# A change to a kernel

A Trainium2 kernel in Tile. Each change is traced through the code before it is run; then its result is given, and at the end why.

## The inputs

From the reference program:

~~~python
D_MODEL = 1024
BATCH = 1
SEQ = 256
DEPTH = 2
DEC_BATCH = 8
DEC_SEQ = 8
PAST_LEN = 2048
PAGE_SIZE = 128
GLA_HEADS = 4
GLA_DK = D_MODEL // 8
GLA_DV = D_MODEL // 4
GLA_GATE_RANK = 16
GLA_GATE_NORM = 16.0
GLA_CHUNK = 64
RWKV_HEAD = 64
RWKV_HEADS = D_MODEL // RWKV_HEAD
RWKV_WIDTH = RWKV_HEADS * RWKV_HEAD
RWKV_DECAY_LORA = 64
RWKV_A_LORA = 64
RWKV_G_LORA = 128
RWKV_GN_EPS = 64e-5
LRU_WIDTH = D_MODEL
LRU_BLOCKS = 8
LRU_BLOCK = LRU_WIDTH // LRU_BLOCKS
LRU_C = 8.0
CONV_W = 4
SSD_INNER = D_MODEL
SSD_HEADDIM = 64
SSD_HEADS = SSD_INNER // SSD_HEADDIM
SSD_GROUPS = 2
SSD_STATE = 128
SSD_CHUNK = 64
SSD_CONV_CH = SSD_INNER + 2 * SSD_GROUPS * SSD_STATE
D_FF = -(-8 * D_MODEL // (3 * 256)) * 256
NORM_EPS = 1e-6
GLA_COLS = 2 * GLA_HEADS * GLA_DK + 2 * GLA_HEADS * GLA_DV + GLA_GATE_RANK
RWKV_COLS = 3 * RWKV_WIDTH + RWKV_DECAY_LORA + RWKV_A_LORA + RWKV_G_LORA
IN0 = GLA_COLS + RWKV_COLS
MIX0 = GLA_HEADS * GLA_DV + RWKV_WIDTH
~~~

The reference program's inputs, by name, type and shape:

~~~text
x_prompt: float32 [1, 256, 1024]
x_sample: float32 [8, 8, 1024]
state_gla: float32 [8, 4, 128, 256]
state_rwkv: float32 [8, 16, 64, 64]
state_rwkv_shift: float32 [8, 3328]
state_lru: float32 [8, 1024]
state_lru_conv: float32 [8, 3, 1024]
state_ssd: float32 [8, 16, 64, 128]
state_ssd_conv: float32 [8, 3, 1536]
w_in0: float32 [1024, 6416]
gla_w_a2: float32 [16, 512]
gla_b_a: float32 [512]
gla_g_norm: float32 [256]
rwkv_mu: float32 [3328]
rwkv_w0: float32 [1024]
rwkv_w2: float32 [64, 1024]
rwkv_a0: float32 [1024]
rwkv_a2: float32 [64, 1024]
rwkv_g2: float32 [128, 1024]
rwkv_k_k: float32 [1024]
rwkv_k_a: float32 [1024]
rwkv_r_k: float32 [16, 64]
rwkv_ln_w: float32 [1024]
rwkv_ln_b: float32 [1024]
w_out0: float32 [2048, 1024]
w_in1: float32 [1024, 4624]
lru_conv_w: float32 [4, 1024]
lru_conv_b: float32 [1024]
lru_w_r: float32 [8, 128, 128]
lru_b_r: float32 [8, 128]
lru_w_i: float32 [8, 128, 128]
lru_b_i: float32 [8, 128]
lru_lambda: float32 [1024]
ssd_conv_w: float32 [4, 1536]
ssd_conv_b: float32 [1536]
ssd_dt_bias: float32 [16]
ssd_a_log: float32 [16]
ssd_d: float32 [16]
ssd_norm_w: float32 [1024]
w_out1: float32 [2048, 1024]
g_mix: float32 [2, 1024]
g_ffn: float32 [2, 1024]
w_ffn_gate: float32 [2, 1024, 2816]
w_ffn_up: float32 [2, 1024, 2816]
w_ffn_down: float32 [2, 2816, 1024]
g_final: float32 [1024]
~~~

## The kernel

This version passes the check below. Parts that the changes do not touch are left out, as marked.

~~~python
import math
from contextlib import ExitStack
import concourse.bass as bass
import concourse.tile as tile
from concourse import mybir
from concourse._compat import with_exitstack
from concourse.masks import make_identity
F32 = mybir.dt.float32
F32R = mybir.dt.float32r
I32 = mybir.dt.int32
AF = mybir.ActivationFunctionType
OP = mybir.AluOpType
AX = mybir.AxisListType
PSUM = bass.MemoryType.PSUM
P = 128
D = 1024
KD = 8
NP_ = 256
NS = 64
NT = 320
NB = 8
DFF = 2816
KF = DFF // P
R0 = 3088
GAMMA = math.exp(-0.5)
LNEXP = "natural_log_exp_and_others"
class Net:
    def __init__(self, ctx, tc, A, O):
        self.ctx, self.tc, self.nc, self.A, self.O = ctx, tc, tc.nc, A, O
        self.n = 0
        self.cst = ctx.enter_context(tc.tile_pool(name="cst", bufs=1))
        self.wp = ctx.enter_context(tc.tile_pool(name="wp", bufs=1))
        self.xp = ctx.enter_context(tc.tile_pool(name="xp", bufs=1))
        self.sp = ctx.enter_context(tc.tile_pool(name="sp", bufs=1))
        self.ps = ctx.enter_context(tc.tile_pool(name="ps", bufs=1, space=PSUM))
        self.dr = ctx.enter_context(tc.tile_pool(name="dr", bufs=1, space=bass.MemoryType.DRAM))
        self.NSP = 8
        self.wide, self.turn, self.nlo = False, 0, 0
        self.dq = self.nc.sync
        self.NACC, self.NMX, self.NBX = self.PS
    def nm(self, s):
        self.n += 1
        return f"{s}_{self.n}"
    def t(self, pool, shape, tag, bufs=1, dt=F32):
        bufs = self.BUFS.get(tag, bufs)
        return pool.tile(list(shape), dt, name=self.nm(tag), tag=tag, bufs=bufs)
    def acc(self):
        self.turn += 1
        return self.bx() if self.wide and self.turn % 5 in (1, 3) else self.t(self.ps, [P, 512], "acc", self.NACC)
    def mx(self):
        return self.t(self.ps, [P, 512], "mx", self.NMX)
    def bx(self):
        return self.t(self.ps, [P, 512], "bx", self.NBX) if self.NBX else self.mx()
    def traced(self):
        return self.nc.cur_bb.bb.instructions
    def after(self, start, ins):
        for i in self.traced()[start:]:
            if i.engine is not None:
                self.tc.add_manual_dep(i, ins.name, mybir.DependencyInfo(
                    mybir.DependencyClass.NoSync, mybir.DependencyReason.DATA), reason="order of the stages")
    def tables(self, name):
        t = self.traced()
        ins = next(i for i in reversed(t) if i.engine == mybir.EngineType.Activation)
        start = len(t)
        self.nc.scalar.preload_act_table_set(name)
        self.after(start, ins)
    def act(self, out, in_, f, scale=1.0, bias=None):
        if bias is None:
            self.nc.scalar.activation(out, in_, f, scale=scale)
        else:
            self.nc.scalar.activation(out, in_, f, scale=scale, bias=bias)
    def tt(self, out, a, b, op, eng=None):
        (eng or self.nc.vector).tensor_tensor(out, a, b, op=op)
    def stt(self, out, a, s, b, op0, op1):
        self.nc.vector.scalar_tensor_tensor(out, a, s, b, op0=op0, op1=op1)
    def mm(self, out, l, r, start=True, stop=True):
        self.nc.tensor.matmul(out, l, r, start=start, stop=stop)
    def tr(self, out, in_):
        k = in_.shape[0]
        self.nc.tensor.transpose(out, in_, self.ident[:k, :k])
    def sel(self, ap, pattern, base, cm, fill=0.0, op=None):
        self.nc.gpsimd.affine_select(out=ap, in_=ap, pattern=pattern, compare_op=op or OP.is_ge,
                                     fill=fill, base=base, channel_multiplier=cm)
    def consts(self):
        nc, c = self.nc, self.cst
        self.ident = self.t(c, [P, P], "ident")
        make_identity(nc, self.ident)
        self.one = self.t(c, [P, 1], "one")
        nc.gpsimd.memset(self.one, 1.0)
        self.ones = self.t(c, [P, P], "ones")
        nc.gpsimd.memset(self.ones, 1.0)
        self.eps = {}
        for v in (1e-6, 1e-5, 64e-5):
            e = self.t(c, [P, 1], f"eps{len(self.eps)}")
            nc.gpsimd.memset(e, v)
            self.eps[v] = e
    def rows_in(self, out, rows):
        ps = self.mx()
        n = rows.shape[0]
        for r0 in range(0, n, P):
            k = min(P, n - r0)
            s = self.t(self.cst, [P, P], "rows", 3)
            self.dq.dma_start(out=s[:k], in_=rows[r0:r0 + k])
            self.tr(ps[:, r0:r0 + k], s[:k])
        self.nc.vector.tensor_copy(out, ps[:, :n])
    def rows_out(self, cols, *dst):
        n = cols.shape[1]
        for r0 in range(0, n, P):
            k = min(P, n - r0)
            ps = self.mx()
            self.tr(ps[:k, :P], cols[:, r0:r0 + k])
            s = self.t(self.cst, [P, P], "rows", 3)
            self.nc.vector.tensor_copy(s[:k], ps[:k, :P])
            for c0, rows in dst:
                lo, hi = max(r0, c0), min(r0 + k, c0 + rows.shape[0])
                if lo < hi:
                    self.dq.dma_start(out=rows[lo - c0:hi - c0], in_=s[lo - r0:hi - r0])
    def params(self, pool, tag, specs, dq=None):
        nc = self.nc
        rows = sum(s[2] for s in specs)
        raw = self.t(self.cst, [P, P], "rows", 3)
        at, r = {}, 0
        for name, ap, n in specs:
            (dq or self.dq).dma_start(out=raw[r:r + n, :], in_=ap)
            at[name] = (r, n)
            r += n
        ps = self.mx()
        self.tr(ps[:, :rows], raw[:rows, :])
        col = self.t(pool, [P, rows], tag + "c")
        nc.vector.tensor_copy(col, ps[:, :rows])
        return {k: col[:, a:a + n] for k, (a, n) in at.items()}
    def split(self, src, pool=False):
        s = self.t(self.sp, [P, 2, NT], "sp", self.NSP, F32R)
        self.act(s[:, 0, :], src, AF.Copy)
        self.tt(s[:, 1, :], src, s[:, 0, :].bitcast(F32), OP.subtract, self.nc.gpsimd if pool else None)
        return s
    def wraw(self, w, r0, nk, c0, nc_):
        raw = self.t(self.wp, [P, 8, P], "wraw", 3)
        self.nc.sync.dma_start(out=raw[:, :nk, :nc_],
                               in_=w[r0:r0 + nk * P, c0:c0 + nc_].rearrange("(k p) c -> p k c", p=P))
        return raw
    def wload(self, w, r0, nk, c0, nc_):
        raw = self.early.pop(0) if self.early else self.wraw(w, r0, nk, c0, nc_)
        res = []
        for k0 in range(0, nk, 4):
            n = min(4, nk - k0)
            hi, lo = (self.t(self.wp, [P, 4, P], t, 5, F32R)[:, :n, :nc_] for t in ("whi", "wlo"))
            r = raw[:, k0:k0 + n, :nc_]
            self.act(hi, r, AF.Copy)
            self.nlo += 1
            self.tt(lo, r, hi.bitcast(F32), OP.subtract, self.nc.gpsimd if not self.wide and self.nlo % self.PLO == 0 else None)
            res += [(hi[:, k], lo[:, k]) for k in range(n)]
        return res
    def lin(self, acc, w, r0, xs, c0, nc_=P, start=True, stop=True):
        n = len(xs)
        for k0 in range(0, n, 8):
            nk = min(8, n - k0)
            for k, (hi, lo) in enumerate(self.wload(w, r0 + k0 * P, nk, c0, nc_)):
                x = xs[k0 + k]
                a = start and k0 + k == 0
                z = stop and k0 + k == n - 1
                o = acc[:nc_, :NT]
                self.mm(o, hi, x[:, 0, :], a, False)
                self.mm(o, hi, x[:, 1, :], False, False)
                self.mm(o, lo, x[:, 0, :], False, z)
    def rstd(self, sq, n, eps, out):
        ps = self.mx()
        for i, s in enumerate(sq):
            self.mm(ps[:, :NT], self.ones, s, i == 0, i == len(sq) - 1)
        self.act(out, ps[:, :NT], AF.Ln, 1.0 / n, self.eps[eps])
        self.act(out, out, AF.Exp, -0.5)
    def sumsq(self, x, c, tmp, eng=None, tables=LNEXP):
        if c == 0:
            self.sq = []
        self.sq.append(tmp())
        self.act(self.sq[-1], x[:, c, :], AF.Square)
        if 0 < c < KD - 1:
            q = self.sq.pop()
            self.tt(self.sq[0], self.sq[0], q, OP.add, eng or self.nc.gpsimd)
        if c == KD - 2 and tables:
            self.tables(tables)
    def norm_r(self, sq=None):
        r = self.t(self.cst, [P, NT], "nr")
        self.rstd(sq or self.sq, D, 1e-6, r)
        return r
    def norm(self, tmp, x, g, r, room, first, when):
# ... lines 187 to 196 left out
        h.sq, h.when = sq, when
        h.r, h.src, h.g = r, x, g
        return h
    def proj(self, h, w, c0, n=P):
        a = self.acc()
        if h.first == 0:
            self.lin(a, w, 0, h.x, c0, n)
            return a[:n, :NT]
        h.first -= 1
        h.calls += 1
        self.lin(a, w, 0, h.raw, c0, n)
        if h.r is None:
            h.r = self.norm_r(h.sq)
        t = h.tmp()[:n]
        self.tt(t, a[:n, :NT], h.r[:n], OP.mult)
        if h.calls == h.when:
            h.x = []
            for c in range(KD):
                y = self.t(self.sp, [P, NT], "hy", 2)
                self.stt(y, h.src[:, c, :], h.g[:, c:c + 1], h.r, OP.mult, OP.mult)
                h.x.append(self.split(y, c % 3 == 2 and not self.wide))
        return t
    def new_x(self):
        return self.t(self.xp, [P, KD, NT], "x")
    def load_x(self, pool):
        nc, A = self.nc, self.A
        self.x = self.new_x()
        raws = []
        self.early = []
        for hf in range(2):
            for g, (src, n) in enumerate(((A['x_prompt'][0, 0:128, :], 128), (A['x_prompt'][0, 128:256, :], 128),
                                          (A['x_sample'].rearrange("b t d -> (b t) d"), 64))):
                r = self.t(pool, [P, 512], f"xin{g}", 2)
                nc.sync.dma_start(out=r[:n, :], in_=src[:, hf * 512:hf * 512 + 512])
                raws.append((r, n))
            self.early.append(self.wraw(A['w_in0'], 0, 8, R0 + 3072 + hf * P, P))
        return raws
    def turn_x(self, raws):
        for c in range(KD):
            ps = self.acc()
            for g in range(3):
                r, n = raws[c // 4 * 3 + g]
                self.tr(ps[:, g * P:g * P + n], r[:n, c % 4 * P:(c % 4 + 1) * P])
            self.nc.vector.tensor_copy(self.x[:, c, :], ps[:, :NT])
    def ffn(self, layer, g, r, last=None, aside=None):
        nc, A = self.nc, self.A
        wg, wu, wd = (A[n][layer] for n in ('w_ffn_gate', 'w_ffn_up', 'w_ffn_down'))
        with self.tc.tile_pool(name=f"ffn{layer}", bufs=1, reuse_waits="tile") as p:
# ... lines 245 to 247 left out
            for m in range(KF):
# ... lines 249 to 257 left out
                hid.append(z)
                if m == 5 and aside:
                    aside(p)
            if last is not None:
                f = self.final(p, last)
            for m in range(KD):
                ad = self.acc()
                self.lin(ad, wd, 0, hid, m * P)
                if last is not None and m:
                    f.chunk(m - 1)
                self.tt(self.x[:, m, :], self.x[:, m, :], ad[:, :NT], OP.add)
# ... lines 269 to 293 left out
    def final(self, p, g):
# ... lines 295 to 299 left out
        def chunk(c):
            y = self.t(p, [P, NT], "fy", 2)
            self.act(y, self.x[:, c, :], AF.Copy, g[:, c:c + 1])
            z = f.z = self.mx()
            for i, (c0, _) in enumerate(cols):
                self.tr(z[:, i * P:(i + 1) * P], y[:, c0:c0 + P])
            if c < KD - 1:
                nc.vector.tensor_copy(o[:, :, c * P:(c + 1) * P], z[:, :384].rearrange("p (i v) -> p i v", i=3))
# ... lines 308 to 327 left out
        return f
    def masks0(self, pool):
        nc = self.nc
        mp = self.t(pool, [P, 2, 64], "mkp")
# ... lines 332 to 362 left out
        nc.gpsimd.memset(self.rst[:, NP_::8], 0.0)
    def mix_shift(self, acc, ch, dst):
        nc = self.nc
        m = self.prev[ch % 2]
        self.act(dst, acc, AF.Copy, self.omu[:, ch:ch + 1])
        self.act(m[:, 1:NT], acc[:, 0:NT - 1], AF.Copy, self.p0['mu'][:, ch:ch + 1])
        nc.vector.tensor_copy(self.shg[:, :, ch], acc[:, 255:NT:8])
        nc.gpsimd.tensor_copy(m[:, NP_::8], self.shT[:, :, ch])
        self.tt(dst, dst, m, OP.add, nc.gpsimd)
    def layer0(self):
        nc, A, O, tc = self.nc, self.A, self.O, self.tc
        with ExitStack() as cx:
            self.l0 = p = cx.enter_context(tc.tile_pool(name="l0", bufs=1, reuse_waits="tile"))
            self.m0 = cx.enter_context(tc.tile_pool(name="m0", bufs=1, reuse_waits="tile"))
# ... lines 377 to 404 left out
            W = A['w_in0']
# ... lines 406 to 416 left out
            G = self.gla_front(h, W)
# ... lines 418 to 433 left out
    def shift_out(self):
        v = lambda o: o.rearrange("b (c p) -> (b c) p", p=P)
        self.rows_out(self.shg.rearrange("p j c -> p (j c)"), (0, v(self.O[4])), (26, v(self.O[11])))
    PS = 3, 3, 2
    NG0, NGO = 7, 4
    PLO = 99999
    BUFS = {'AR': 2}
    def f1(self, role, bufs=1):
        return self.t(self.m0, [P, NT], role, bufs)
    def vp(self):
        return self.t(self.m0, [P, 384], "vp", 2)
    def b2(self):
        return self.t(self.m0, [P, 512], "b2", 4)
# ... lines 447 to 476 left out
    def rwkv_back(self, q):
        self.rwkv_sample(q)
        self.rwkv_inverse(q)
        self.rwkv_prompt(q)
        return self.rwkv_norm(q)
    def rwkv_pair(self, q, m, i, h, W, kr, kn):
# ... lines 483 to 486 left out
        vp = self.vp()
        nc.gpsimd.memset(vp[:, 0:64], 0.0)
        v = vp[:, 64:384]
        for dst, ch in ((r, m), (v, 16 + m)):
            self.mix_shift(self.proj(h, W, R0 + ch * P), ch, dst)
        cs = slice(m * P, (m + 1) * P)
        wa = self.t(self.m0, [P, P], "wl", 2)
# ... lines 494 to 513 left out
        kk = self.f1("kk")
        self.stt(kk, kr, col('k_k'), kn, OP.mult, OP.mult)
        BK = self.t(self.m0, [P, 640], "BK", 2).rearrange("p (c a t) -> p c a t", c=5, a=2)
# ... lines 517 to 560 left out
                        q.SV[64:128, i, c, hh * 64:hh * 64 + 64])
        self.act(q.BV[:, i, :, :], z[:, :NT].rearrange("p (c v) -> p c v", c=5), AF.Copy)
    def solve(self, U, X, tmp, n):
        nc = self.nc
        r = U.shape[0]
        nc.gpsimd.memset(X, 0.0)
        Xf = X.rearrange("p a b -> p (a b)")
        nc.gpsimd.memset(Xf[:, 0::n + 1], 1.0)
        for i in range(n - 2, -1, -1):
            k = n - 1 - i
            t3 = tmp[:, :k * k].rearrange("p (c j) -> p c j", j=k)
            self.tt(t3, X[:, i + 1:, i + 1:].rearrange("p j c -> p c j"),
                    U[:, i, i + 1:].unsqueeze(1).to_broadcast([r, k, k]), OP.mult)
            nc.vector.tensor_reduce(X[:, i, i + 1:], t3, axis=AX.X, op=OP.add, negate=True)
    def rwkv_inverse_s(self, q):
        nc = self.nc
        usd = self.t(self.dr, [2, 2, 64, 8], "usd", 2)
        xsd = self.t(self.dr, [2, 2, 64, 8], "xsd", 2)
        t = self.t(self.m0, [P, 320], "ti", 1)
        us, U, X, xr, T = (t[:64, 0:32], t[:32, 64:128], t[:32, 128:192], t[:, 192:208], t[:32, 256:320])
        nc.vector.tensor_reduce(us.rearrange("p (g t) -> p g t", t=8),
                                q.GS[0:64].rearrange("p m h (b t) -> p (m h) t b", t=8), axis=AX.X, op=OP.add)
        self.dq.dma_start(out=usd.rearrange("m h s t -> s (m h) t"), in_=us.rearrange("p (g t) -> p g t", t=8))
        self.dq.dma_start(out=U, in_=usd.rearrange("m h (b s) t -> (m h b) (s t)", s=8))
        v = lambda x: x.rearrange("p (s t) -> p s t", t=8)
        self.solve(v(U), v(X), T, 8)
        self.dq.dma_start(out=xsd.rearrange("m h (b s) t -> (m h b) (s t)", s=8), in_=X)
        x3 = xr.rearrange("p (m t) -> p m t", m=2)
        for hh in range(2):
            self.dq.dma_start(out=x3[hh * 64:hh * 64 + 64], in_=xsd[:, hh].rearrange("m s t -> s m t"))
        q.Ts = self.t(self.m0, [P, 2, 64], "rts", 1)
        for m in range(2):
            self.tt(q.Ts[:, m, :].rearrange("p (b t) -> p b t", t=8),
                    x3[:, m, :].unsqueeze(1).to_broadcast([P, 8, 8]),
                    self.mkb.unsqueeze(2).to_broadcast([P, 8, 8]), OP.mult)
    def rwkv_inverse(self, q):
        nc = self.nc
        U = self.t(self.m0, [P, 32, 32], "U", 1)
        X = self.t(self.m0, [P, 32, 8], "X", 1)
        T = self.t(self.m0, [P, 512], "T", 1)
# ... lines 601 to 616 left out
        XT = U.rearrange("p t s -> p (t s)")[:, :256].rearrange("p (t g) -> p t g", g=32)
        nc.vector.transpose(XT, X.rearrange("p s t -> p t s"))
        q.Tt = Tt = self.t(self.m0, [P, 2, 4, 64], "Tt", 1)
        for a in range(2):
            for b in range(2):
                src = XT[a * 64 + b * 32:a * 64 + b * 32 + 32].rearrange("p t (b g h) -> p h g b t", b=2, h=2)
                for hh in range(2):
                    o = hh * 64 + b * 32
                    c = b * 32 + a * 16
                    d = Tt[o:o + 32].rearrange("p m c t -> p (m c) t")[:, :, c:c + 16]
                    d = d.rearrange("p g (b t) -> p g b t", b=2)
                    (nc.gpsimd if hh else nc.vector).tensor_copy(d, src[:, hh])
        for hh in range(2):
            nc.gpsimd.memset(Tt[hh * 64 + 32:hh * 64 + 64, :, :, 0:32], 0.0)
# ... lines 631 to 652 left out
    def rwkv_sa(self, q, c, R):
        pair = [self.bx(), self.bx()]
        for m in range(2):
            for hh in range(2):
                hs = slice(hh * 64, hh * 64 + 64)
                self.mm(pair[hh][0:64, m * 64:m * 64 + 64], (q.Tt[hs, m, c, :] if c < 4 else q.Ts[hs, m, :]),
                        R[hs, m, :])
        for hh in range(2):
            hs, z = slice(hh * 64, hh * 64 + 64), pair[hh]
            self.act(q.SV[0:64, :, c, hs], z[0:64, :128].rearrange("p (m k) -> p m k", m=2), AF.Copy, -1.0)
    def rwkv_y(self, q, c, S):
        z = self.bx()
        for m in range(2):
            for hh in range(2):
                hs = slice(hh * 64, hh * 64 + 64)
                if S is not None:
                    self.mm(z[hs, m * 64:m * 64 + 64], S[hs, m, :], q.AR[hs, m, c, 1, :], m == 0, False)
        for m in range(2):
            for hh in range(2):
                hs = slice(hh * 64, hh * 64 + 64)
                self.mm(z[hs, m * 64:m * 64 + 64], q.SV[:, m, c, hs], q.G[:, m, c, hh, :], S is None and m == 0, m == 1)
        return z[:, :128].rearrange("p (m t) -> p m t", m=2)
    def rwkv_prompt(self, q):
        nc = self.nc
        S = None
        for c in range(4):
            R = q.BV[:, :, c, :]
            if c:
# ... lines 681 to 685 left out
                R = self.t(self.m0, [P, 2, 64], "rw", 2)
# ... lines 687 to 704 left out
            S = Sn
# ... lines 706 to 712 left out
    def rwkv_sample(self, q):
# ... lines 714 to 716 left out
        for m in range(2):
# ... lines 718 to 730 left out
            ST.append(s)
            for b in range(NB):
                for hh in range(2):
                    hs = slice(hh * 64, hh * 64 + 64)
                    self.mm(z[hs, m * P + b * 16:m * P + b * 16 + 16], s[hs, b, :],
                            q.AR[hs, m, 4, :, b * 8:b * 8 + 8])
        zz = z[:, :256].rearrange("p (m b a t) -> p m b a t", m=2, b=NB, a=2)
        RT = self.t(self.m0, [P, 2, 64], "rw", 2)
        Yz = self.t(self.m0, [P, 2, 64], "ryz", 1)
# ... lines 740 to 747 left out
        R = self.t(self.m0, [P, 2, 64], "rw", 2)
# ... lines 749 to 752 left out
        for m in range(2):
            z, xs = self.bx(), []
            for hh in range(2):
                hs = slice(hh * 64, hh * 64 + 64)
                x = self.b2().rearrange("p (b v) -> p b v", v=64)
                self.tt(x, q.SV[:, m, 4, hs].unsqueeze(1).to_broadcast([P, NB, 64]),
                        self.mkb.unsqueeze(2).to_broadcast([P, NB, 64]), OP.mult, None if hh else nc.gpsimd)
                xs.append(x)
            for hh in range(2):
# ... lines 762 to 764 left out
            self.tt(s, z.rearrange("p (b v) -> p b v", v=64), s, OP.add)
            self.tt(s, s, q.wc[:, m, 4:12].unsqueeze(2).to_broadcast([P, NB, 64]), OP.mult)
            y = self.bx()
            for bq in range(4):
# ... lines 769 to 777 left out
    def rwkv_norm(self, q):
        nc, p0 = self.nc, self.p0
        yc, sq = (self.t(self.m0, [P, 2, NT], "fn", 2) for _ in range(2))
        for i in range(2):
            Y = q.BV[:, i].rearrange("p c t -> p (c t)")
# ... lines 783 to 803 left out
            self.tt(bv, y, z[:, :NT], OP.mult)
            res.append(bv)
        return res
    def masks_gla(self, pool):
        nc = self.nc
        f = self.g1_()
        nc.gpsimd.memset(f, 1.0)
        pr = f[:, 0:NP_].rearrange("p (g c t) -> p g c t", g=2, c=2)
        self.sel(pr, [[0, 2], [64, 2], [1, 64]], 0, -1)
        self.sel(pr, [[0, 2], [-64, 2], [0, 64]], 0, 1)
        sm = f[:, NP_:NT].rearrange("p (b t) -> p b t", t=8)
        self.sel(sm, [[8, 8], [1, 8]], 0, -1)
        self.sel(sm, [[-8, 8], [0, 8]], 0, 1)
        self.mkg = self.t(pool, [P, NT], "mkg", 1, I32)
        nc.vector.tensor_copy(self.mkg, f)
        self.PT = [self.t(pool, [P, NT], f"PT{i}") for i in range(2)]
        for t in self.PT:
            nc.gpsimd.memset(t, 0.0)
        self.identR = self.t(pool, [P, P], "idr", 1, F32R)
        nc.vector.tensor_copy(self.identR, self.ident)
    def stack(self, src, first):
        t = self.g1_(F32R)
        v = t[:, :256].rearrange("p (b a t) -> p b a t", b=NB, a=4)
        hi, lo = (v[:, :, 0::2], v[:, :, 1::2]) if first else (v[:, :, 0:2], v[:, :, 2:4])
        s = src[:, NP_:NT].rearrange("p (b t) -> p b t", t=8)
        for a in range(2):
            self.act(hi[:, :, a], s, AF.Copy)
        for a in range(2):
            self.tt(lo[:, :, a], s, hi[:, :, 0].bitcast(F32), OP.subtract)
        return t
    def g1_(self, dt=F32):
        return self.t(self.m0, [P, NT], "gg", self.NG0, dt)
    def gla_front(self, h, W):
        nc, A, O, p0 = self.nc, self.A, self.O, self.p0
        self.masks_gla(self.l0)
        hgn = self.t(self.l0, [P, 2], "hgn")
        nc.vector.tensor_scalar(hgn, p0['g_n'], 0.5, None, op0=OP.mult)
        a2, al = self.t(self.m0, [P, 512], "S0", 4)[:16], self.g1_()[:16]
        self.dq.dma_start(out=a2, in_=A['gla_w_a2'])
        self.act(al, self.proj(h, W, 2048, 16), AF.Copy)
        b = self.t(self.m0, [P, 4, NT], "gb")
        M = [self.g1_() for _ in range(4)]
# ... lines 846 to 856 left out
            self.tt(M[i], M[i], b[:, i], OP.subtract)
            nc.vector.tensor_tensor_scan(b[:, i], self.rst, M[i], 0.0, op0=OP.mult, op1=OP.add)
        return b, hgn
    def gla_head(self, i, G, h, W):
        nc, A, O = self.nc, self.A, self.O
        b, hgn = G
        b = b[:, i]
        E1, E2, E3 = self.g1_(), self.g1_(), self.g1_()
        self.act(E1, b, AF.Exp, 1.0 / 16)
        self.act(E2, b, AF.Exp, -1.0 / 16)
        for lo, hi, n, l in ((0, NP_, 4, 64), (NP_, NT, NB, 8)):
            x = b[:, lo:hi].rearrange("p (c t) -> p c t", t=l)
            self.tt(E3[:, lo:hi].rearrange("p (c t) -> p c t", t=l), x[:, :, l - 1:l].to_broadcast([P, n, l]), x,
                    OP.subtract, nc.gpsimd)
        self.act(E3, E3, AF.Exp, 1.0 / 16)
        qd, kd, kc = self.g1_(), self.g1_(), self.g1_()
        a = self.proj(h, W, i * P)
        self.stt(qd, a, P ** -0.5, E1, OP.mult, OP.mult)
        a = self.proj(h, W, 512 + i * P)
        self.tt(kd, a, E2, OP.mult)
        self.tt(kc, a, E3, OP.mult)
        z = self.mx()
        for g in range(2):
            self.mm(z[:, g * P:(g + 1) * P], kd[:, g * P:(g + 1) * P], qd[:, g * P:(g + 1) * P])
        self.mm(z[:64, NP_:NT], kd[:, NP_:NT], qd[:, NP_:NT])
        PT = self.PT[i % 2]
        nc.vector.copy_predicated(PT[:, :NP_], self.mkg[:, :NP_], z[:, :NP_])
        nc.vector.copy_predicated(PT[:64, NP_:NT], self.mkg[:64, NP_:NT], z[:64, NP_:NT])
        v = []
        for j in range(2):
            t = self.g1_()
            self.act(t, self.proj(h, W, 1024 + i * 256 + j * P), AF.Copy)
            v.append(t)
        vt = self.t(self.m0, [P, 512], "gvt", 1).rearrange("p (g v) -> p g v", g=2)
        vs = self.g1_()[:, :256]
        kt = self.t(self.m0, [P, 256], "gkt", 1).rearrange("p (g k) -> p g k", g=2)
        z = self.mx()
# ... lines 894 to 903 left out
        self.act(kt, z[:, :256].rearrange("p (g k) -> p g k", g=2), AF.Copy)
        ks, ys = self.stack(kc, True), [self.stack(x, False) for x in v]
        zk = self.t(self.ps, [P, 512], "mx", self.NMX, F32R)
        zv = self.t(self.ps, [P, 512], "mx", self.NMX, F32R)
        for g in range(2):
            nc.tensor.transpose(zk[:, g * P:(g + 1) * P], ks[:, g * P:(g + 1) * P], self.identR)
            for j in range(2):
                nc.tensor.transpose(zv[:, g * 256 + j * P:g * 256 + j * P + P], ys[j][:, g * P:(g + 1) * P],
                                    self.identR)
        kst = self.g1_(F32R)[:, :256].rearrange("p (g k) -> p g k", g=2)
        vst = self.t(self.m0, [P, 512], "gvs", 1, F32R).rearrange("p (g v) -> p g v", g=2)
        self.act(kst, zk[:, :256].rearrange("p (g k) -> p g k", g=2), AF.Copy)
        self.act(vst, zv.rearrange("p (g v) -> p g v", g=2), AF.Copy)
        S = [None]
        for c in range(4):
# ... lines 919 to 923 left out
            z = pair[c % 2]
            Sn = self.g1_()[:, :256]
            if c:
                self.stt(Sn, S[-1], E1[:, c * 64 + 63:c * 64 + 64], z[:, :256], OP.mult, OP.add)
            else:
                self.act(Sn, z[:, :256], AF.Copy)
            S.append(Sn)
        self.dq.dma_start(out=O[2][0, i], in_=S[4])
        o = [self.t(self.m0, [P, NT], "go", self.NGO) for _ in range(2)]
        Z = [self.mx(), self.mx()]
        for j in range(2):
            js = slice(j * P, (j + 1) * P)
            for g in range(2):
                self.mm(Z[j][:, g * P:(g + 1) * P], vt[:, g, js], PT[:, g * P:(g + 1) * P], g == 0, False)
            self.mm(Z[j][:, NP_:NT], vs[:64, js], PT[:64, NP_:NT], False, False)
            for c in range(1, 4):
                self.mm(Z[j][:, c * 64:c * 64 + 64], S[c][:, js], qd[:, c * 64:c * 64 + 64], False, False)
        sd = A['state_gla'].rearrange("(g b) h k v -> b h k g v", b=4)
        so = O[9].rearrange("(g b) h k v -> b h k g v", b=4)
        Ss = []
        for b4 in range(4):
            S0 = self.t(self.m0, [P, 512], "S0", 4).rearrange("p (g v) -> p g v", g=2)
            self.dq.dma_start(out=S0, in_=sd[b4, i])
            Ss.append(S0)
            for g in range(2):
                c0 = NP_ + (g * 4 + b4) * 8
                for j in range(2):
                    self.mm(Z[j][:, c0:c0 + 8], S0[:, g, j * P:(j + 1) * P], qd[:, c0:c0 + 8], False,
                            b4 == 3 and g == 1)
        sq = [self.g1_(), self.g1_()]
        for j in range(2):
            self.act(sq[j], Z[j][:, :NT], AF.Square)
        for j in range(2):
            self.act(o[j], Z[j][:, :NT], AF.Copy)
        for half in range(2):
            pair = [self.mx(), self.mx()]
            for g in range(2):
                for x in range(2):
                    r = slice(64 * half + 32 * x, 64 * half + 32 * x + 32)
                    self.mm(pair[x][:, g * 256:(g + 1) * 256], kst[r, g, :], vst[r, g, :])
            for x in range(2):
                b4 = 2 * half + x
                S0 = Ss[b4]
                for g in range(2):
                    e = NP_ + 8 * (g * 4 + b4) + 7
                    self.stt(S0[:, g, :], S0[:, g, :], E1[:, e:e + 1], pair[x][:, g * 256:(g + 1) * 256], OP.mult, OP.add)
                self.dq.dma_start(out=so[b4, i], in_=S0)
        r = self.g1_()
        if 'g' in self.TB:
            self.tables(LNEXP)
        self.rstd(sq, 256, 1e-5, r)
        res = []
        for j in range(2):
            t = o[j]
            a = self.proj(h, W, 2064 + i * 256 + j * P)
            th = self.g1_()
            self.act(th, a, AF.Tanh, 0.5)
            self.stt(th, th, 1.0, a, OP.add, OP.mult)
# ... lines 982 to 984 left out
        return res
    def softplus(self, pool, out, u):
        nc = self.nc
        r, n = u.shape
        e, z, q = (pool(r, n) for k in "ezq")
        self.act(e, u, AF.Abs)
        self.act(e, e, AF.Exp, -1.0)
# ... lines 992 to 1000 left out
        self.stt(out, q, 2.0, z, OP.mult, OP.add)
    def masks1(self, pool):
        nc = self.nc
        self.mk1p, self.mk1s = self.t(pool, [P, 64], "mk1p"), self.t(pool, [64, 64], "mk1s")
        nc.gpsimd.memset(self.mk1p, 1.0)
        nc.gpsimd.memset(self.mk1s, 1.0)
        for b in (0, 64):
            self.sel(self.mk1p[b:b + 64], [[1, 64]], 0, -1)
        self.sel(self.mk1s, [[1, 64]], 0, -1)
        self.sel(self.mk1s.rearrange("p (b t) -> p b t", t=8), [[-8, 8], [0, 8]], 0, 1)
        self.last = []
        for r in (63, 127):
            t = self.t(pool, [P, P], f"last{r}")
            nc.gpsimd.memset(t, 1.0)
            self.sel(t, [[0, P]], -r, 1)
            self.sel(t, [[0, P]], r, -1)
            self.last.append(t)
        m = self.t(pool, [P, 4], "mk32")
        nc.gpsimd.memset(m, 1.0)
        self.sel(m, [[-32, 4]], 0, 1)
        self.sel(m, [[32, 4]], 31, -1)
        self.mk32 = m
        self.rs16 = self.t(pool, [16, NT], "rs16")
        nc.gpsimd.memset(self.rs16, 1.0)
        nc.gpsimd.memset(self.rs16[:, 0:NP_:64], 0.0)
        nc.gpsimd.memset(self.rs16[:, NP_::8], 0.0)
        self.idr1 = self.t(pool, [P, P], "idr1", 1, F32R)
        nc.vector.tensor_copy(self.idr1, self.ident)
    def g1(self, dt=F32):
        return self.t(self.m1, [P, NT], "g1", self.NG1, dt)
    LS, LM, CP, LC = 0, 0, 0, 0
    TB = 'n'
    CE_, NXP = 0, 3
    XC0, XCF, XC1 = 1, 3, 3
    ORD = 's04B'
    NG1, NS4, L1F, FF = 10, 13, 4, 4
    def s4(self):
        return self.t(self.m1, [P, 1024], "s4", self.NS4)
    def conv(self, acc, ch, n, w, b, st, out):
        nc = self.nc
        E = self.CE_ and nc.gpsimd or nc.vector
        tap = lambda j: w[:, j * n + ch:j * n + ch + 1]
        v = lambda t, m: t.rearrange("p (b j c) -> p b j c", j=3, c=n)[:, :, :, ch]
        x, y = (self.t(self.m1, [P, 347], k, self.NXP) for k in ("cx", "cy"))
        xs, ys = (t[:, 259:].rearrange("p (b t) -> p b t", t=11) for t in (x, y))
        E.memset(x[:, 0:3], 0.0)
# ... lines 1047 to 1049 left out
        after = v(st[1], 9)
# ... lines 1051 to 1057 left out
    def conv_states(self, state, n, tag):
        st = self.t(self.l1, [P, 24 * n], tag + "i")
        self.rows_in(st, state.rearrange("b j (c p) -> (b j c) p", p=P))
        return st, self.t(self.l1, [P, 27 * n], tag + "o")
    def conv_out(self, st, n, prompt, sample):
        r = lambda o: o.rearrange("b j (c p) -> (b j c) p", p=P)
        self.rows_out(st[1], (0, r(sample)), (24 * n, r(prompt)))
    def layer1_prep(self, _):
# ... lines 1066 to 1078 left out
        self.hbr, self.hbi = (self.t(p, [P, 8], n) for n in ("hbr", "hbi"))
        for dst, n in ((self.hbr, 'br'), (self.hbi, 'bi')):
            nc.vector.tensor_scalar(dst, p1[n], 0.5, None, op0=OP.mult)
        nl, pl = self.t(p, [P, 8], "nl"), self.t(p, [P, 8], "pl")
        with tc.tile_pool(name="spl", bufs=1, reuse_waits="tile") as q:
# ... lines 1084 to 1102 left out
    def layer1(self, r):
        nc, A, O, tc = self.nc, self.A, self.O, self.tc
        with ExitStack() as cx:
            self.m1 = cx.enter_context(tc.tile_pool(name="m1", bufs=1, reuse_waits="tile"))
# ... lines 1107 to 1110 left out
            W = A['w_in1']
# ... lines 1112 to 1126 left out
    def lru_front(self, n0, h, W):
        nc, A, p1 = self.nc, self.A, self.p1
        E = self.t(self.m1, [P, 4, NT], "lre", 1)
# ... lines 1130 to 1168 left out
    def lru_gate(self, n, hs, h, W):
        x, s = self.g1(), self.g1()
        self.act(x, self.proj(h, W, n * P), AF.Copy)
        self.act(s, x, AF.Square)
        self.stt(s, s, 1.0 / 0.044715, x, OP.add, OP.mult)
        self.act(s, s, AF.Tanh, 0.044715 * math.sqrt(2.0 / math.pi))
        self.stt(s, s, 1.0, x, OP.add, OP.mult)
        self.stt(hs, s, 0.5, hs, OP.mult, OP.mult)
    def layer1_states(self, _):
        O = self.O
        self.conv_out(self.lpad, 8, O[6], O[13])
        self.conv_out(self.spad, 12, O[8], O[15])
        v = lambda o: o.rearrange("b (n p) -> (b n) p", p=P)
        self.rows_out(self.lsg.rearrange("p j n -> p (j n)"), (0, v(O[5])), (8, v(O[12])))
    def ssd_dt(self, h, W):
# ... lines 1184 to 1186 left out
        R = self.t(pl, [96, NT], "R3")
# ... lines 1188 to 1191 left out
        ps = self.mx()
# ... lines 1193 to 1199 left out
        ps = self.mx()
# ... lines 1201 to 1236 left out
        ps = self.mx()
        for g, n in ((0, P), (1, P), (2, 64)):
            self.tr(ps[:n, g * 96:g * 96 + 96], R[:, g * P:g * P + n])
        TK = self.t(pl, [P, 3, 96], "TK")
        nc.vector.tensor_copy(TK[:, 0:2], ps[:, :192].rearrange("p (g c) -> p g c", g=2))
        nc.vector.tensor_copy(TK[:64, 2], ps[:64, 192:288])
        ps = self.mx()
# ... lines 1244 to 1247 left out
        for x, tk, r in ((q.L[0], TK[:, 0, 32:48], P), (q.L[1], TK[:, 1, 32:48], P), (q.Ls, TK[:64, 2, 32:48], 64)):
            self.tt(x, x, tk.unsqueeze(2).to_broadcast([r, 16, 64]), OP.subtract, self.LS and nc.gpsimd)
            (nc.gpsimd if self.LM else nc.vector).tensor_scalar(x, x, 0.0, None, op0=OP.min)
            self.act(x, x, AF.Exp)
        q.TK, q.dec = TK, dec
        return q
    def ssd_front(self, q, h, W):
        nc, A, O, p1 = self.nc, self.A, self.O, self.p1
        pl, TK, dec = self.m1, q.TK, q.dec
        def silu(ch, pool, tag, bufs):
            a = self.proj(h, W, 3072 + ch * P)
            y = self.g1()
            self.conv(a, ch, 12, p1['sw'], p1['sb'], self.spad, y)
            t = self.g1()
            self.act(t, y, AF.Tanh)
            o = self.t(pool, [P, NT], tag, bufs)
            self.stt(o, t, 1.0, y, OP.add, OP.mult)
            return o
        B, q.C = [], []
        for gr in range(2):
            B.append(silu(8 + gr, pl, "bc", 4))
            q.C.append(silu(10 + gr, pl, "bc", 4))
        for gr in range(2):
            z = self.mx()
            for c in range(4):
                o = slice((c % 2) * 64, (c % 2) * 64 + 64)
                t = slice(c * 64, c * 64 + 64)
                self.mm(z[o, (c // 2) * 64:(c // 2) * 64 + 64], B[gr][:, t], q.C[gr][:, t])
            self.mm(z[0:64, 128:192], B[gr][:, NP_:], q.C[gr][:, NP_:])
            cb = self.g1()
            hs = slice(gr * 8, gr * 8 + 8)
            for g in range(2):
                self.tt(cb[:, g * 64:g * 64 + 64], z[:, g * 64:g * 64 + 64], self.mk1p, OP.mult)
                self.tt(q.L[g][:, hs], q.L[g][:, hs], cb[:, g * 64:g * 64 + 64].unsqueeze(1).to_broadcast([P, 8, 64]),
                        OP.mult, self.LC and nc.gpsimd)
            self.tt(cb[:64, 128:192], z[:64, 128:192], self.mk1s, OP.mult)
            self.tt(q.Ls[:, hs], q.Ls[:, hs], cb[:64, 128:192].unsqueeze(1).to_broadcast([64, 8, 64]), OP.mult,
                    self.LC and nc.gpsimd)
        BT = self.t(pl, [P, 2, 2, P], "BT")
        z = self.mx()
        for gr in range(2):
            for g in range(2):
                self.tr(z[:, (gr * 2 + g) * P:(gr * 2 + g + 1) * P], B[gr][:, g * P:(g + 1) * P])
        self.act(BT, z.rearrange("p (a g s) -> p a g s", a=2, g=2), AF.Copy)
        q.Bx = []
        for gr in range(2):
            s = self.stack1(B[gr][:, NP_:], False)
            z = self.t(self.ps, [P, 512], "mx", self.NMX, F32R)
            for g in range(2):
                nc.tensor.transpose(z[:, g * P:(g + 1) * P], s[:, g * P:(g + 1) * P], self.idr1)
            x = self.t(pl, [P, 2, 4, P], "Bx", 2, F32R)
            b = self.g1()
            self.act(b[:, :256], z[:, :256].bitcast(F32), AF.Copy)
            for g in range(2):
# ... lines 1302 to 1306 left out
        XW = [self.s4().rearrange("p (h e) -> p h e", e=64) for _ in range(2)]
        for g, n in ((0, P), (1, P), (2, 64)):
            for hf in range(2):
                z = self.mx()
                for m in range(4):
                    self.tr(z[:n, m * P:(m + 1) * P], q.xs[hf * 4 + m][:, g * P:g * P + n])
                hs = slice(hf * 8, hf * 8 + 8)
                self.tt(q.XD[g][:n, hs], z[:n].rearrange("p (h e) -> p h e", e=64),
                        TK[:n, g, hs].unsqueeze(2).to_broadcast([n, 8, 64]), OP.mult)
                if g < 2:
                    self.tt(XW[g][:, hs], q.XD[g][:, hs],
                            TK[:, g, 64 + hf * 8:72 + hf * 8].unsqueeze(2).to_broadcast([P, 8, 64]), OP.mult,
                            nc.gpsimd)
        q.S = [None]
        for c2 in range(2):
            new = [self.s4().rearrange("p (h e) -> p h e", e=64) for _ in range(2)]
            for gr in range(2):
                pair = [self.mx(), self.mx()]
                hs = slice(gr * 8, gr * 8 + 8)
                for x in range(2):
                    r = slice(x * 64, x * 64 + 64)
                    self.mm(pair[x], BT[r, gr, c2, :], XW[c2][r, hs].rearrange("p h e -> p (h e)"))
                for x in range(2):
                    c, S, zz = 2 * c2 + x, new[x], pair[x].rearrange("p (h e) -> p h e", e=64)
# ... lines 1331 to 1338 left out
        S = q.S.pop()
        o = self.s4().rearrange("p (m s) -> p m s", m=8)
        for hf in range(2):
            z = self.mx()
            for m in range(4):
                mm_ = hf * 4 + m
                self.tr(z[:, m * P:(m + 1) * P], S[:, 2 * mm_:2 * mm_ + 2].rearrange("p h e -> p (h e)"))
            self.act(o[:, hf * 4:hf * 4 + 4], z.rearrange("p (m s) -> p m s", m=4), AF.Copy)
        self.dq.dma_start(out=O[7][0].rearrange("(m a) e s -> (a e) m s", a=2), in_=o)
        return q
    def stack1(self, s, first):
        t = self.g1(F32R)
        v = t[:, :256].rearrange("p (b a t) -> p b a t", b=NB, a=4)
        hi, lo = (v[:, :, 0::2], v[:, :, 1::2]) if first else (v[:, :, 0:2], v[:, :, 2:4])
        s = s.rearrange("p (b t) -> p b t", t=8)
        for a in range(2):
            self.act(hi[:, :, a], s, AF.Copy)
        for a in range(2):
            self.tt(lo[:, :, a], s, hi[:, :, 0].bitcast(F32), OP.subtract)
        return t
    def ssd_back(self, q, h, W, aside=None):
        out = []
        for gr in range(2):
            ys, ss = [], None
            for m in range(gr * 4, gr * 4 + 4):
                y = self.ssd_pair(q, m, h, W)
                ys.append(y)
                if aside:
                    aside(m)
                sq = self.g1()
                self.act(sq, y, AF.Square)
                if ss is None:
                    ss = sq
                else:
                    self.tt(ss, ss, sq, OP.add, self.nc.gpsimd)
            r = self.g1()
            if 's' in self.TB:
                self.tables(LNEXP)
            self.rstd([ss], 512, 1e-5, r)
            for m, y in zip(range(gr * 4, gr * 4 + 4), ys):
                self.stt(y, y, self.p1['nw'][:, m:m + 1], r, OP.mult, OP.mult)
            out += ys
        return out
    def ssd_pair(self, q, m, h, W):
        nc, A, O = self.nc, self.A, self.O
        gr = m // 4
        N = self.s4().rearrange("p (b s) -> p b s", b=NB)
        self.dq.dma_start(out=N, in_=A['state_ssd'][:, 2 * m:2 * m + 2].rearrange("b a e s -> (a e) b s"))
        T = self.s4().rearrange("p (b s) -> p b s", b=NB)
        for hf in range(2):
            z = self.mx()
            for b in range(4):
                self.tr(z[:, b * P:(b + 1) * P], N[:, hf * 4 + b, :])
            self.act(T[:, hf * 4:hf * 4 + 4], z.rearrange("p (b s) -> p b s", b=4), AF.Copy)
        I = self.mx()
        for c in range(1, 4):
            self.mm(I[:, c * 64:c * 64 + 64], q.S[c][:, 2 * m:2 * m + 2].rearrange("p h e -> p (h e)"),
                    q.C[gr][:, c * 64:c * 64 + 64], c == 1, False)
        for b in range(NB):
            c0 = NP_ + b * 8
            self.mm(I[:, c0:c0 + 8], T[:, b, :], q.C[gr][:, c0:c0 + 8], False, b == NB - 1)
        E, F = self.mx(), self.mx()
        for hh in range(2):
            o = slice(hh * 64, hh * 64 + 64)
            hd = 2 * m + hh
            for c in range(4):
                r = slice((c % 2) * 64, (c % 2) * 64 + 64)
                self.mm((E, F)[c % 2][o, c * 64:c * 64 + 64], q.XD[c // 2][r, hd, :], q.L[c // 2][r, hd, :])
            self.mm(E[o, NP_:NT], q.XD[2][:64, hd, :], q.Ls[:, hd, :])
        xw = self.g1()
        self.tt(xw[:, :NS], q.xs[m][:, NP_:], q.DW[:, m, :], OP.mult)
        y = q.xs[m]
        t = self.g1()
        self.tt(t[:, 64:NT], I[:, 64:NT], q.CE[:, m, 64:NT], OP.mult)
        d = self.dcol[:, m:m + 1]
        nc.vector.tensor_scalar(y[:, 0:64], q.xs[m][:, 0:64], d, None, op0=OP.mult)
        self.stt(y[:, 64:NT], q.xs[m][:, 64:NT], d, t[:, 64:NT], OP.mult, OP.add)
        v = lambda x, a, n: x[:, :NT].rearrange("p (c t) -> p c t", t=64)[:, a:a + 2 * n - 1:2, :]
        self.tt(v(y, 0, 3), v(y, 0, 3), v(E, 0, 3), OP.add)
        self.tt(v(y, 1, 2), v(y, 1, 2), v(F, 1, 2), OP.add)
        s = self.stack1(xw[:, :NS], True)
        z = self.t(self.ps, [P, 512], "mx", self.NMX, F32R)
        for g in range(2):
            nc.tensor.transpose(z[:, g * P:(g + 1) * P], s[:, g * P:(g + 1) * P], self.idr1)
        st = self.g1(F32R)
        self.act(st[:, :256], z[:, :256], AF.Copy)
        for g in range(2):
            z = self.mx()
            self.mm(z, st[:, g * P:(g + 1) * P], q.Bx[gr][:, g].rearrange("p b s -> p (b s)"))
            for b4 in range(4):
                b = g * 4 + b4
                e = NP_ + 8 * b + 7
                self.stt(N[:, b, :], N[:, b, :], q.CE[:, m, e:e + 1], z[:, b4 * P:(b4 + 1) * P], OP.mult, OP.add)
        self.dq.dma_start(out=O[14][:, 2 * m:2 * m + 2].rearrange("b a e s -> (a e) b s"), in_=N)
        a = self.proj(h, W, 2048 + m * P)
        th = self.g1()
        self.act(th, a, AF.Silu)
        self.tt(y, y, th, OP.mult)
        return y
@with_exitstack
def body(ctx, tc, A, O):
    n = Net(ctx, tc, A, O)
    with tc.tile_pool(name="xin", bufs=1) as p:
# ... lines 1442 to 1451 left out
    n.l1 = ctx.enter_context(tc.tile_pool(name="l1", bufs=1, reuse_waits="tile"))
# ... lines 1453 to 1455 left out
_INS = ['x_prompt', 'x_sample', 'state_gla', 'state_rwkv', 'state_rwkv_shift', 'state_lru', 'state_lru_conv',
# ... lines 1457 to 1461 left out
_OUTS = [(1, 256, 1024), (8, 8, 1024),
         (1, 4, 128, 256), (1, 16, 64, 64), (1, 3328), (1, 1024), (1, 3, 1024), (1, 16, 64, 128), (1, 3, 1536),
         (8, 4, 128, 256), (8, 16, 64, 64), (8, 3328), (8, 1024), (8, 3, 1024), (8, 16, 64, 128), (8, 3, 1536)]
def kernel(**inputs):
    import numpy as _np
    import concourse.bacc as _bacc
    from concourse.bass_utils import run_bass_kernel_spmd as _run
    nc = _bacc.Bacc("TRN2", target_bir_lowering=False, num_devices=1)
    arrays, A, O = {}, {}, []
    for name in _INS:
        a = _np.ascontiguousarray(inputs[name])
        arrays[f"in_{name}_dram"] = a
        A[name] = nc.dram_tensor(f"in_{name}_dram", a.shape, mybir.dt.from_np(a.dtype), kind="ExternalInput").ap()
    for i, shape in enumerate(_OUTS):
        O.append(nc.dram_tensor(f"out_{i}_dram", shape, F32, kind="ExternalOutput").ap())
# ... lines 1477 to 1481 left out
~~~

## The check

Each version is built for the chip and then run in the instruction-level simulator with its race detector on. The run must end, and the outputs must be finite and agree with the reference within bounds. A version can fail by a data race, a semaphore race, a deadlock, NaN or inf, wrong values, a read of memory that it has not written, or a refusal by the build. The simulator fills memory that was never written with NaN and refuses most reads of bytes that still belong to an earlier tile. Tile gives a tile its slot at its first write; tiles of one tag take their slots in the order in which the code first writes them, while other ready work may be reordered; a deadlock over slots is found when the kernel is built.

## Change 1, to the kernel above

~~~diff
--- before.py
+++ after.py
@@ -94,6 +94,10 @@
             e = self.t(c, [P, 1], f"eps{len(self.eps)}")
             nc.gpsimd.memset(e, v)
             self.eps[v] = e
+        self.pick = self.t(c, [P, 4, 8], "pick")
+        nc.gpsimd.memset(self.pick, 0.0)
+        for b in range(4):
+            self.sel(self.pick[b * 32:b * 32 + 32, b], [[-1, 8]], 0, 1, 1.0, OP.not_equal)
     def rows_in(self, out, rows):
         ps = self.mx()
         n = rows.shape[0]
@@ -129,6 +133,8 @@
         col = self.t(pool, [P, rows], tag + "c")
         nc.vector.tensor_copy(col, ps[:, :rows])
         return {k: col[:, a:a + n] for k, (a, n) in at.items()}
+    def spread(self, dst, src):
+        self.nc.gpsimd.tensor_copy(dst[:, :, 0:8], src.rearrange("p (b t) -> p b t", t=8))
     def split(self, src, pool=False):
         s = self.t(self.sp, [P, 2, NT], "sp", self.NSP, F32R)
         self.act(s[:, 0, :], src, AF.Copy)
@@ -576,8 +582,8 @@
         nc = self.nc
         usd = self.t(self.dr, [2, 2, 64, 8], "usd", 2)
         xsd = self.t(self.dr, [2, 2, 64, 8], "xsd", 2)
-        t = self.t(self.m0, [P, 320], "ti", 1)
-        us, U, X, xr, T = (t[:64, 0:32], t[:32, 64:128], t[:32, 128:192], t[:, 192:208], t[:32, 256:320])
+        t = self.t(self.m0, [P, 256], "ti", 1)
+        us, U, X, xr, T = (t[:64, 0:32], t[:32, 64:128], t[:32, 128:192], t[:, 32:48], t[:32, 192:256])
         nc.vector.tensor_reduce(us.rearrange("p (g t) -> p g t", t=8),
                                 q.GS[0:64].rearrange("p m h (b t) -> p (m h) t b", t=8), axis=AX.X, op=OP.add)
         self.dq.dma_start(out=usd.rearrange("m h s t -> s (m h) t"), in_=us.rearrange("p (g t) -> p g t", t=8))
@@ -819,6 +825,9 @@
         self.PT = [self.t(pool, [P, NT], f"PT{i}") for i in range(2)]
         for t in self.PT:
             nc.gpsimd.memset(t, 0.0)
+        self.QZ = [self.t(pool, [P, 8, 32], f"QZ{i}") for i in range(2)]
+        for t in self.QZ:
+            nc.gpsimd.memset(t, 0.0)
         self.identR = self.t(pool, [P, P], "idr", 1, F32R)
         nc.vector.tensor_copy(self.identR, self.ident)
     def stack(self, src, first):
@@ -872,6 +881,8 @@
         qd, kd, kc = self.g1_(), self.g1_(), self.g1_()
         a = self.proj(h, W, i * P)
         self.stt(qd, a, P ** -0.5, E1, OP.mult, OP.mult)
+        QZ = self.QZ[i % 2]
+        self.spread(QZ, qd[:, NP_:NT])
         a = self.proj(h, W, 512 + i * P)
         self.tt(kd, a, E2, OP.mult)
         self.tt(kc, a, E3, OP.mult)
@@ -945,11 +956,16 @@
             S0 = self.t(self.m0, [P, 512], "S0", 4).rearrange("p (g v) -> p g v", g=2)
             self.dq.dma_start(out=S0, in_=sd[b4, i])
             Ss.append(S0)
-            for g in range(2):
-                c0 = NP_ + (g * 4 + b4) * 8
-                for j in range(2):
-                    self.mm(Z[j][:, c0:c0 + 8], S0[:, g, j * P:(j + 1) * P], qd[:, c0:c0 + 8], False,
-                            b4 == 3 and g == 1)
+        y = self.mx()
+        for g in range(2):
+            for b4 in range(4):
+                self.mm(y[32 * b4:32 * b4 + 32, g * 256:(g + 1) * 256], QZ[:, g * 4 + b4, :], Ss[b4][:, g, :], g == 0)
+        yt = self.t(self.m0, [P, 512], "gvs", 1)
+        self.act(yt, y, AF.Copy)
+        for g in range(2):
+            for j in range(2):
+                self.mm(Z[j][:, NP_ + g * 32:NP_ + g * 32 + 32], yt[:, g * 256 + j * P:g * 256 + (j + 1) * P],
+                        self.pick.rearrange("p b t -> p (b t)"), False, g == 1)
         sq = [self.g1_(), self.g1_()]
         for j in range(2):
             self.act(sq[j], Z[j][:, :NT], AF.Square)
@@ -1360,6 +1376,9 @@
         out = []
         for gr in range(2):
             ys, ss = [], None
+            q.CZ = self.t(self.m1, [P, 8, 32], "cz", 1)
+            self.nc.gpsimd.memset(q.CZ, 0.0)
+            self.spread(q.CZ, q.C[gr][:, NP_:])
             for m in range(gr * 4, gr * 4 + 4):
                 y = self.ssd_pair(q, m, h, W)
                 ys.append(y)
@@ -1394,9 +1413,16 @@
         for c in range(1, 4):
             self.mm(I[:, c * 64:c * 64 + 64], q.S[c][:, 2 * m:2 * m + 2].rearrange("p h e -> p (h e)"),
                     q.C[gr][:, c * 64:c * 64 + 64], c == 1, False)
-        for b in range(NB):
-            c0 = NP_ + b * 8
-            self.mm(I[:, c0:c0 + 8], T[:, b, :], q.C[gr][:, c0:c0 + 8], False, b == NB - 1)
+        z = self.mx()
+        for hf in range(2):
+            for b in range(4):
+                self.mm(z[32 * b:32 * b + 32, hf * P:(hf + 1) * P], q.CZ[:, hf * 4 + b, :], T[:, hf * 4 + b, :],
+                        hf == 0)
+        yt = self.g1()
+        self.act(yt[:, :256], z[:, :256], AF.Copy)
+        for hf in range(2):
+            c0 = NP_ + hf * 32
+            self.mm(I[:, c0:c0 + 32], yt[:, hf * P:(hf + 1) * P], self.pick.rearrange("p b t -> p (b t)"), False, hf == 1)
         E, F = self.mx(), self.mx()
         for hh in range(2):
             o = slice(hh * 64, hh * 64 + 64)
~~~

### Trace

1. The diff in order.
 - `consts`: new `pick` [128,4,8] in `cst`, a memset, then four `sel` calls.
 - `spread`: a GpSimd copy into columns 0:8 of each 32-wide block.
 - `rwkv_inverse_s`: `ti` shrinks from 320 to 256 columns; `xr` moves to 32:48 and `T` to 192:256.
 - `masks_gla`: two `QZ` tiles [128,8,32] in `l0`, zeroed.
 - `gla_head`, front: `spread(QZ, qd[:, NP_:NT])`.
 - `gla_head`, state product: one new `mx` bank `y`, a new tile `yt` of tag `"gvs"`, and `pick` matmuls into `Z[j]`.
 - `ssd_back`: `q.CZ` of tag `cz`, one buffer.
 - `ssd_pair`: a new `mx` bank `z`, a `g1` tile `yt`, and two `pick` matmuls into `I`.

2. `pick`. Does each select put a one in the right place? For b=0 the slice is partitions 0..31, block 0, with value p - t; where it is nonzero the input stays, else 1.0 is filled. With the partition counted from the slice start, b=3 gives ones at (96+t, 3, t). `masks1` relies on that same counting with `mk1p[b:b+64]` and base 0 for b=0 and b=64, so the counting is settled by passing code. The memset covers all 128 partitions before the selects. The operands are in SBUF, which GpSimd may touch.

3. `ti`. Do the moved views overlap? `us` is columns 0:32, `xr` 32:48, `U` 64:128, `X` 128:192, `T` 192:256. They are disjoint. `solve` with n=8 uses at most k=7, so 49 of the 64 columns of `T`; `xr` has 16 columns, split m=2 by t=8. Nothing leaves the tile.

4. `QZ`. For head 0 `QZ[0]` is used, for head 1 `QZ[1]`, for heads 2 and 3 the same tiles again. Columns 8:32 stay zero from `masks_gla`, and columns 0:8 are rewritten for each head from `qd`, which the `stt` just above writes in full. The source view is [128,8,8], equal to the destination view. Tile orders the rewrite at head 2 after the reads of head 0.

5. Arithmetic of `y`. At g=0, b4=0 the output is partitions 0..31, columns 0:256, with start true; the last trip g=1, b4=3 writes partitions 96..127, columns 256:512, with start false. The Trainium skill's page on PSUM says a `first_mm` clears the bits of the whole bank over the quadrants written. Each quadrant gets one such clear at g=0, so the g=1 write finds clear bits and overwrites. All 128 rows are written, rows 8..31 of each quadrant being zeros. N=256 fits a bank. The later product puts yt[32*b4+t, g*256+j*128+v] at column NP_+g*32+b4*8+t, equal to the old `c0` plus t. `vs` has already written those columns of `Z[j]`, so start=False adds. The values are right if the instructions can run.

6. Slots of tag `gvs`. The existing holder is `vst = self.t(self.m0, [P, 512], "gvs", 1, F32R)`, and the new tile is `yt = self.t(self.m0, [P, 512], "gvs", 1)`. `BUFS = {'AR': 2}` as printed does not raise `gvs`, so there is one slot. Is `vst` dead when `yt` is first written by `self.act(yt, y, AF.Copy)`? It is not. The later loop `for half in range(2)` has `self.mm(pair[x][:, g * 256:(g + 1) * 256], kst[r, g, :], vst[r, g, :])`. The release of `vst` depends on all its accessors, so on the eight matmuls of that loop, which stand after `yt` in the code.

7. Can those matmuls be moved ahead of `yt`? They need `pair = [self.mx(), self.mx()]`. `PS = 3, 3, 2` gives NMX=3. The `mx` tiles first written before them, in code order, are `Z[0]`, `Z[1]` and `y`. With three slots:
 - `Z[0]` and `Z[1]` are held until the Square and Copy activations, which follow the `pick` matmuls into them, and those read `yt`.
 - `y` is held until `self.act(yt, y, AF.Copy)` has read it.
 So `pair[0]` gets no slot before `yt` is written.

8. The circle. `yt`'s write needs the `gvs` slot, hence the release of `vst`; that needs the `pair` matmuls; these need an `mx` slot, hence the release of `y` or a `Z`; each of those needs `yt` written. Does any link break? The earlier `zk` and `zv` are drained by the `kst` and `vst` copies and add no free bank beyond the three. `S0` has four slots, all held by `Ss`, and gives no other way out. `acc` and `bx` are other tags. Reordering of ready work does not help, since no member is ready. Even one freed bank would not be enough, since both halves must finish with `vst`. The old code had no `yt` and no `y`: `Z` needed only `S0` and `qd`, so it drained and the pair followed. The circle closes at head 0, i=0.

9. Could the left-out lines change this? Lines 919 to 923 sit in the prompt state loop, before `Z`, and the `gvs` and `mx` requests of the circle are all printed. A left-out change of NMX or `BUFS` for layer 0 is not visible and is not assumed.

10. `ssd_back` and `ssd_pair`. `q.CZ` has one slot; the second group's memset waits for the reads of m=3, which stand before it and need nothing later. The memset and the copy on GpSimd touch one tile and are ordered by Tile. In `ssd_pair`, `I` is first written, then `z`; `z` is drained by `act(yt[:, :256], ...)` into a fresh `g1`, after which `E` and `F` take the other two banks: `I`, `E`, `F` make three. Bits of `I`: c=1 starts and clears the bank, so hf=0 overwrites columns 256:288 and hf=1 columns 288:320. The 32-row blocks of `z` are fully written, with zeros from `CZ`. No circle shows there.

11. Space. The growth is 128 bytes per partition in `cst`, 2 KiB in `l0` less 256 bytes of `ti`, and 1 KiB in `m1`. The totals cannot be formed from the printed lines.

12. Weighing. Masks, columns, accumulation bits and layer 1 hold. The reuse of `gvs` while `vst` still has later readers, together with all three `mx` banks held by `Z[0]`, `Z[1]` and `y`, closes a circle that exists on every schedule. It should be met when the slots are assigned at the build, before any value is computed. The forecast is a deadlock.

Verdict before the run: it deadlocks (chance of passing: 4 in 100).

### Result

The version deadlocked.

~~~text
DeadlockException: Deadlock detected!
Tile S0_695_3332 (needed by I-3333, InstDMACopy from kernel.py::957) is waiting for a slot of tag 'S0' of pool 'm0' (bufs=4); all of that tag's slots are held by S0_441_2092, S0_442_2094, S0_443_2096, S0_444_2098.
Tile x_1150_5537 (needed by I-5538, InstDMACopy from kernel.py::291) is waiting for a slot of tag 'x' of pool 'xp' (bufs=1); all of that tag's slots are held by x_121_543.
Tile wl_839_4067 (needed by I-4068, InstDMACopy from kernel.py::500) is waiting for a slot of tag 'wl' of pool 'm0' (bufs=2); all of that tag's slots are held by wl_585_2827, wl_618_3000.
Tile sp_1142_5513 (needed by I-5514, InstActivation from kernel.py::69) is waiting for a slot of tag 'sp' of pool 'sp' (bufs=8); all of that tag's slots are held by sp_79_404, sp_81_409, sp_83_414, sp_85_419, sp_87_424, sp_89_429, sp_91_434, sp_93_439.
Tile vp_826_3985 (needed by I-3986, InstMemset from kernel.py::494) is waiting for a slot of tag 'vp' of pool 'm0' (bufs=2); all of that tag's slots are held by vp_572_2745, vp_605_2918.
Tile mx_449_2121 (needed by I-2123, InstMatmult from kernel.py::77) is waiting for a slot of tag 'mx' of pool 'ps' (bufs=3); all of that tag's slots are held by mx_439_2078, mx_440_2079, mx_445_2100.
Tile gvs_446_2109 (needed by I-2110, InstActivation from kernel.py::69) is waiting for a slot of tag 'gvs' of pool 'm0' (bufs=1); all of that tag's slots are held by gvs_428_2056.
Tile kk_569_2737 (needed by I-2738, InstActivation from kernel.py::69) is waiting for a slot of tag 'kk' of pool 'm0' (bufs=1); all of that tag's slots are held by kk_561_2692.
Tile X_1006_4866 (needed by I-4874, InstTensorCopy from kernel.py::616) is waiting for a slot of tag 'X' of pool 'm0' (bufs=1); all of that tag's slots are held by X_752_3626.
Tile wg_797_3877 (needed by I-3878, InstDMACopy from kernel.py::808) is waiting for a slot of tag 'wg' of pool 'm0' (bufs=1); all of that tag's slots are held by wg_795_3870.
[cut]
~~~

## Trying a fix

Step 8 found it: gvs_446_2109 is `yt`, blocked by gvs_428_2056 (`vst`); mx_449_2121 is `pair[0]`, blocked by mx_439_2078 and mx_440_2079 (`Z`) and mx_445_2100 (`y`). Tag `gvt` serves instead: `vt` has its last printed readers before `yt`, at equal size and dtype.

~~~diff
--- before.py
+++ after.py
@@ -961,5 +961,5 @@
             for b4 in range(4):
                 self.mm(y[32 * b4:32 * b4 + 32, g * 256:(g + 1) * 256], QZ[:, g * 4 + b4, :], Ss[b4][:, g, :], g == 0)
-        yt = self.t(self.m0, [P, 512], "gvs", 1)
+        yt = self.t(self.m0, [P, 512], "gvt", 1)
         self.act(yt, y, AF.Copy)
         for g in range(2):
~~~

The `vt` matmuls into `Z` need nothing from `yt`, so the `gvt` slot falls free, the copy drains `y`, the `pick` products finish `Z`, and `pair` gets banks while `vst` stays alive. The next head's `vt` waits only for the `pick` products. No space is added beyond change 1. What remains is the unseen space total, the left-out lines and a fault in layer 1 that the deadlock hid; the traced arithmetic there holds, so a pass is likely. Chance of passing: 88 in 100.

The patched version stopped with an error in the simulator.

~~~text
RuntimeError: I-2105: start=False matmul into mx_445_2100 outside an open accumulation group in that PSUM bank (none started, already stopped, or the data belongs to another group): missing start=True?
~~~

### A second try, on top of the first

The first fault is gone: the build ended, and a fault that the deadlock hid now shows. mx_445_2100 is `y`. Its four products of g=0 likely are I-2101 to I-2104; I-2105 would be g=1, b4=0. The call passes only `g == 0`, so `stop` keeps its default True: each g=0 product opens and closes its group, and the g=1 products come with start=False after the close. The change's own `mm` line into `y` set this off. Nothing is summed across g, since the columns are disjoint, so each product should be a group of its own, as in `pair[x]` from `kst` and `vst`. A later start clears bits, not data. `ssd_pair` has the same slip with `hf == 0` on `z`, and it is mended too.

~~~diff
--- before.py
+++ after.py
@@ -960,5 +960,5 @@
         for g in range(2):
             for b4 in range(4):
-                self.mm(y[32 * b4:32 * b4 + 32, g * 256:(g + 1) * 256], QZ[:, g * 4 + b4, :], Ss[b4][:, g, :], g == 0)
+                self.mm(y[32 * b4:32 * b4 + 32, g * 256:(g + 1) * 256], QZ[:, g * 4 + b4, :], Ss[b4][:, g, :])
         yt = self.t(self.m0, [P, 512], "gvt", 1)
         self.act(yt, y, AF.Copy)
@@ -1417,6 +1417,5 @@
         for hf in range(2):
             for b in range(4):
-                self.mm(z[32 * b:32 * b + 32, hf * P:(hf + 1) * P], q.CZ[:, hf * 4 + b, :], T[:, hf * 4 + b, :],
-                        hf == 0)
+                self.mm(z[32 * b:32 * b + 32, hf * P:(hf + 1) * P], q.CZ[:, hf * 4 + b, :], T[:, hf * 4 + b, :])
         yt = self.g1()
         self.act(yt[:, :256], z[:, :256], AF.Copy)
~~~

Every product into `y` and `z` now starts and stops its own group on columns and quadrants that no other product writes, so no start=False is left there. The `pick` products do use start=False, but the groups of `Z[j]` and `I` stay open until their last one stops them. Slots and space are unchanged and the build already ended. What is left is a race or a wrong value further on; the index arithmetic holds, so a pass is likely. Chance of passing: 91 in 100.

The patched version passed the check.

The run confirms both repairs together, though the patched version was not run on a chip. The deadlock is cured, and the change is kept but for the tag of `yt` and the start flags of the products into `y` and `z`. The hunk on `z` in `ssd_pair` was not run alone, so its need is read from the code.

## Why change 1 failed

A slot is freed only after all accessors of its tile, also those that stand later in the code. A tile that takes over a one-slot tag must therefore not feed the work that frees the banks for those accessors. Before the change no second tile used `gvs` in a head, and `Z` drained without one. `vt` has no such late reader on the printed lines.

The second rule is one of accumulation groups. In the simulator a start=False matmul, as this kernel's `mm` issues it, must join a group still open in its bank, and `mm` closes the group by default. On trn2 the stop flag has no observable effect, by the Trainium skill's page on PSUM: the bits cleared at `g == 0` let the `g == 1` products overwrite, as step 5 says. So this second refusal is the checker's: on trn2 the second patch leaves the values as they were and only satisfies the check, while the first patch cures the deadlock. The old lines kept start=False products inside the groups of `Z[j]` and `I`, which stayed open until the last one.

On a chip. The build stops while the instructions are being ordered, so no program exists and nothing reaches a chip.

The trace in hindsight. The forecast of a deadlock was right; steps 6 to 8 decided it.
- Step 5, "The values are right if the instructions can run": the bits are right, but the default stop was overlooked, and the simulator refused a product into `y`. Step 10 passes over the same default in `z`, and step 12 then counts layer 1 as sound.
- Step 8, "`Z` needed only `S0` and `qd`": false; `Z[j]` also takes `vt`, `PT`, `vs` and `S[c]`, all available without `yt`.
- Step 8, "Even one freed bank would not be enough": its reason does not show it. The `stt` that drains `pair[0]` needs nothing of `pair[1]`, so one bank could be used in turn (not run).
- Step 11, "2 KiB in `l0` less 256 bytes of `ti`": `ti` is in `m0`, so `l0` grows by the full 2048 bytes.

Step 9 rightly set the left-out lines aside. The patched version keeps `pick`, `QZ`, `CZ` and `ti`, and it passed, so the doubt about space is settled for this check.

To carry over. When a new tile must wait for an old tile's slot, list the old tile's accessors that come later in the code, then check whether they need anything, here PSUM slots, that only the new tile's write or its readers can free. For each start=False matmul, check also that its group is still open, as this simulator asks.
